# A change to a kernel

A Trainium2 kernel in raw Bass. Each change is traced through the code before it is run; then its result is given, and at the end why.

## The inputs

From the reference program:

~~~python
D_MODEL = 1024
BATCH = 1
SEQ = 512
DEPTH = 1
GRID_W = 64
CTX_LEN = 256
N_MIXERS = 2
N_CONV_LAYERS = (DEPTH + N_MIXERS - 1) // N_MIXERS
N_DELTA_LAYERS = DEPTH // N_MIXERS
CONV_WIDTH = 31
DN_HEADS = 8
DN_HEAD_DIM = D_MODEL // DN_HEADS
DN_SHORT_CONV = 5
DN_CHUNK = 64
N_DIRS = 2
DN_QKV = 3 * D_MODEL
DN_IN = 4 * D_MODEL + 2 * N_DIRS * DN_HEADS
FFN_HIDDEN = 4 * D_MODEL
EPS = 1e-6
DEPTH_2 = 2
N_DIFF_HEADS = 6
DIFF_HEAD_DIM = 64
DIFF_V_DIM = 2 * DIFF_HEAD_DIM
N_FOURIER_GROUPS = 4
FOURIER_GROUP_DIM = 64
ATTN_QK_W = N_DIFF_HEADS * 2 * DIFF_HEAD_DIM
ATTN_V_W = N_DIFF_HEADS * DIFF_V_DIM
FOURIER_W = N_FOURIER_GROUPS * FOURIER_GROUP_DIM
EVEN_IN_W = 2 * ATTN_QK_W + ATTN_V_W + FOURIER_W
EVEN_MIX_W = ATTN_V_W + FOURIER_W
CONV_K = 3
N_EXPERTS = 16
EC_CAPACITY_FACTOR = 2
D_EXPERT = 1024
ROPE_BASE = 10000.0
Q_BLOCK = 128
N_EVEN = (DEPTH_2 + 1) // 2
N_ODD = DEPTH_2 // 2
_drawn_inputs = setup_inputs
def setup_inputs(seed=0):
    out = dict(first_inputs(seed))
    for name, value in second_inputs(seed + 1).items():
        if name != "x":
            out[name + "_2"] = value
    return out
def setup_inputs(seed=0):
    import zlib
    import numpy as np
    out = dict(_drawn_inputs(seed))
    spreads = {}
    factors = {'norm1_g': 8.0,
     'norm2_g': 4.751,
     'conv_b_pw1': 8.0,
     'conv_b_dw': 6.403,
     'conv_ln_g': 8.0,
     'conv_ln_b': 8.0,
     'conv_b_pw2': 6.919,
     'norm_mix_2': 4.344,
     'norm_ffn_2': 5.709,
     'attn_q_norm_2': 8.0,
     'attn_k_norm_2': 8.0,
     'lam_q2_2': 3.125,
     'lam_k2_2': 2.686,
     'attn_subln_2': 8.0}
    for name, (base, spread) in spreads.items():
        noise = np.random.default_rng([zlib.crc32(name.encode()), seed]).standard_normal(out[name].shape)
        drawn = base * np.exp(spread * noise) if base else spread * noise
        out[name] = __import__('jax').numpy.asarray(drawn.astype(out[name].dtype))
    for name, factor in factors.items():
        out[name] = (out[name] * factor).astype(out[name].dtype)
    return out
~~~

## The kernel

This version passes the check below. Parts that the changes do not touch are left out, as marked.

~~~python
from contextlib import ExitStack
import numpy as np
import concourse.bass as bass
from concourse import mybir
F32 = mybir.dt.float32
ALU = mybir.AluOpType
ACT = mybir.ActivationFunctionType
AX = mybir.AxisListType
P = 128
D = 1024
DT = D // P
N = 512
NT = N // P
# ... lines 14 to 29 left out
PAIRS = E // 2
H = N // 2
# ... lines 32 to 50 left out
COL = {}
# ... lines 52 to 74 left out
        at, w = KCOL[name]
# ... lines 76 to 100 left out
def block_kernel(nc, A, out):
# ... lines 102 to 111 left out
    def add(src, release, slot=None):
# ... lines 113 to 117 left out
        a, part = divmod(rnd, 3)
# ... lines 119 to 140 left out
    for half in range(2):
# ... lines 142 to 191 left out
    for part, half in UNITS:
# ... lines 193 to 206 left out
    for n, (src, slot) in enumerate(stream):
# ... lines 208 to 220 left out
    with ExitStack() as ctx:
        def sb(name, shape, dt=F32):
            return ctx.enter_context(nc.sbuf_tensor(name, shape, dt))
        S = {}
# ... lines 225 to 227 left out
        psum = ctx.enter_context(nc.psum_tensor("psum", [P, 8, 512], F32))
        STAT, MISC = 6, 7
        SCATTER = (6, 7, 4)
        ring = sb("ring", [P, RING * BLK])
        xT = sb("xT", [P, DT, N])
        hT = sb("hT", [P, DT, N])
        arena = sb("arena", [P, 12288])
        K = sb("K", [P, KW])
        vecT = sb("vecT", [P, 5 * P + TAPS])
        cpad = sb("cpad", [P, DT, 32])
        mod_rows = sb("mod_rows", [P, N])
        mod_raw = sb("mod_raw", [P, 9, 2, 16])
        modv = sb("modv", [P, 4, 48])
        gain = sb("gain", [P, 8, DT])
        gain1 = sb("gain1", [P, DT])
        sq = sb("sq", [P, 2, N])
        rms = sb("rms", [P, N])
# ... lines 245 to 250 stand in the diff
        lam_in = sb("lam_in", [P, 4, HD])
        lam_pr = sb("lam_pr", [P, HD])
        lam = sb("lam", [P, 6])
        rw = sb("rw", [P, 2, DT, E])
        small = sb("small", [P, 32])
        logits = sb("logits", [P, NT, E])
        aff = sb("aff", [P, NT, E])
        pos = sb("pos", [P, NT, E])
        top8 = sb("top8", [E, 8])
        def const(name):
            at, w = KCOL[name]
            return K[:, at:at + w]
        ident, cos, sin = const("ident"), const("cos"), const("sin")
# ... lines 264 to 288 left out
        taps = [buf[:, :, :].rearrange("p a b -> p (a b)").rearrange("p (g c i) -> p g c i", g=ROUNDS, c=SHIFTS)
                for buf in (sq, tmp)]
# ... lines 291 to 293 left out
        hid = carve(arena, 0, 16, N)
        ctx_tok = carve(ring, 0, CT, D)
# ... lines 296 to 301 stand in the diff
        x_ms, x_rms, x_inv = (carve(ntok, 16 + 8 * m, 2, NT) for m in range(3))
        c_ms, c_rms, c_inv = (ntok[:, 40 + 2 * m:42 + 2 * m] for m in range(3))
        x_sum = [carve(arena, 10240 + N * m, N) for m in range(2)]
        x_sq = [sq[:, 0, :], sq[:, 1, :], tmp[:, 0, :], tmp[:, 1, :], carve(arena, 11264, N), carve(arena, 11776, N)]
        def mod_acc(s, q):
            if s % 2 == 0:
                return carve(arena, 10240, 4, N)[:, q, :]
            return (tmp if q < 2 else sq)[:, q % 2, :]
# ... lines 310 to 331 left out
        hsum3 = hT[:, 0:4, H:N]
# ... lines 333 to 347 left out
        for name in (
            "vec_in", "taps_in", "x_in", "ctx_in", "const_in", "const_rest", "small_in", "stored",
            "tile_done", "act_free", "dve_free", "act_link", "dve_link", "pool_link", "pads_zero",
# ... lines 351 to 356 stand in the diff
            "qk_stat", "qk_rms", "qk_normed", "qk_rot", "qk_done",
            "scores", "score_half", "neg_max", "probs", "sum_sq", "attn_ready", "attn_turned", "aT_sb", "pv_done", "o_in", "o_stat", "o_ms",
# ... lines 359 to 363 left out
            "hsum_ready", "wsum_ready", "part_done", "m1_copied", "part_read", "conv3_done", "mixed_ready",
        ):
            sem(name)
        FREE = {"act": S["act_free"], "dve": S["dve_free"]}
        def emptied(t0):
            return lambda j: (FREE[tile_free[t0 + j][0]], tile_free[t0 + j][1])
        def moe_added(layer, j):
            return S["acc_added"], 8 * (PAIRS * (layer + 1) - 1) + j + 2
# ... lines 372 to 375 left out
        def w_quarter(slot, r, c):
            return slot_ap(slot)[:, 4 * r:4 * r + 4, H * c:H * c + H]
# ... lines 378 to 389 left out
        def arrived(eng, n):
            slot, value = landed_at[n]
            eng.wait_ge(landed[slot], value)
# ... lines 393 to 400 stand in the diff
        def rows(eng, dst, src, landing="vec_in"):
# ... lines 402 to 404 left out
        def _(sp):
            def load(n):
                src, slot = stream[n]
                if prev_of[n] is not None:
# ... lines 409 to 482 left out
        def _(pool):
# ... lines 484 to 489 left out
            pool.memset(eps[:, :], EPS).then_inc(S["pads_zero"], 1)
            pool.memset(one[:, :], 1.0).then_inc(S["pads_zero"], 1)
            pool.memset(arena[:, 0:2 * UREP], 0.0).then_inc(S["pads_zero"], 1)
            def mod_bias(rnd):
                a, r = divmod(rnd, 3)
                pool.wait_ge(S["mod_raw_ready"], rnd + 1 if rnd < 3 else rnd + 2)
                bias = vecT[:, COL[f"b_mod{a}"] + 16 * r:COL[f"b_mod{a}"] + 16 * r + 16]
                slots = [1, 2] if rnd == 3 else [(0, 1, 3)[a]]
                for m, v in enumerate(slots):
                    ins = pool.tensor_tensor(modv[:, v, 16 * r:16 * r + 16], mod_raw[:, rnd, m, :], bias, ALU.add)
                    if v == slots[-1]:
                        ins.then_inc(S["mod_ready"], 1)
                    else:
# ... lines 503 to 513 stand in the diff
                    else:
                        pool.tensor_tensor(rms[:, :], rms[:, :], sq[:, g % 2, :], ALU.add).then_inc(S["sq_used"], 1)
                    pool.wait_ge(S["sq_used"], g + 1)
            made = []
            def make_gain(n, v, part, g):
                if made:
                    pool.wait_ge(S["gains"], made[-1])
                link(pool.tensor_scalar(gain1[:, :], modv[:, v, part:part + 8], 1.0, None, ALU.add))
                made.append(len(made) + 1)
                pool.tensor_tensor(gain[:, n, :], gain1[:, :], vecT[:, COL[g[0]] + g[1]:COL[g[0]] + g[1] + 8],
                                   ALU.mult).then_inc(S["gains"], 1)
# ... lines 525 to 528 left out
            pool.tensor_copy(feature_w[:, :, 0], const("ones_d")[:, 0:DT]).then_inc(S["feature_w"], 1)
# ... lines 530 to 535 left out
            for m, j in enumerate(PE_CONV):
                if m >= 2:
                    pool.wait_ge(S["tile_done"], T_CV[PE_CONV[m - 2]] + 1)
                elif m == 0:
                    pool.wait_ge(*emptied(T_TAPS)(0))
                    pool.wait_ge(S["sq_used"], DT)
# ... lines 542 to 556 left out
                    pool.tensor_tensor(gain[:, 2, :], gain[:, 2, :], final_g, ALU.mult).then_inc(S["gains"], 1)
# ... lines 558 to 592 left out
        def _(act):
# ... lines 594 to 604 left out
            for m, name in enumerate(("attn_q_norm_2", "attn_k_norm_2")):
# ... lines 606 to 609 left out
            def link(ins):
                link_n[0] += 1
                ins.then_inc(S["act_link"], 1)
# ... lines 613 to 619 stand in the diff
                    act.activation(sq[:, g % 2, 0:width], src[:, j, :], ACT.Square).then_inc(S["sq_ready"], 1)
            def root(n, width=N):
                act.wait_ge(S["sq_used"], DT * n + DT)
                if n:
# ... lines 624 to 629 stand in the diff
                    act.activation(dst[:, j, :], dst[:, j, :], func, bias=bias[:, j:j + 1]).then_inc(S["h_ready"], 1)
            def mod_row(s):
                act.wait_ge(S["mod_row"], s + 1)
                act.activation(mod_rows[:, :], psum[:, MISC, :], ACT.Copy, scale=1.0 if s < 3 else float(P))\
# ... lines 634 to 651 left out
            def pw1(j):
                for m, dst in enumerate((glu_s, glu_a)):
# ... lines 654 to 660 left out
                    act.activation(dst[:, j % 2, :], psum[:, t % 6, :], ACT.Sigmoid if m == 0 else ACT.Identity,
                                   bias=vecT[:, col:col + 1]).then_inc(FREE["act"], 1)
# ... lines 663 to 670 left out
            def conv_out(j):
                t = T_CV[j]
                act.wait_ge(S["tile_done"], t + 1)
                act.activation(cv[:, j, :], psum[:, t % 6, :], ACT.Identity,
                               bias=vecT[:, COL["b_dw"] + j:COL["b_dw"] + j + 1]).then_inc(FREE["act"], 1)
# ... lines 676 to 687 left out
            act.activation(tmp[:, 0, :], psum[:, STAT, :], ACT.Copy).then_inc(S["mean_sb"], 1)
# ... lines 689 to 693 left out
            act.wait_ge(S["gains"], 2)
            for j in range(DT):
                t = T_PW2 + j
                act.wait_ge(S["tile_done"], t + 1)
                if j >= 2:
                    act.wait_ge(S["x_pw2"], j - 1)
# ... lines 700 to 707 stand in the diff
                    p, turned, x = evacs.pop(0)
                    if turned:
# ... lines 710 to 712 left out
            def m1_copy(unit, t, part):
                act.wait_ge(S["mlp_part"], part)
                if unit:
                    act.wait_ge(FREE["dve"], tile_free[t - 1][1])
                act.activation(um, bank_pair(t + 1), ACT.Copy).then_inc(S["mlp_m1"], 1)
            def hid_square(dst, src, freed=None):
# ... lines 719 to 724 left out
                act.activation(dst, dst, ACT.Square).then_inc(S["hid_ready"], 1)
            for half in range(2):
                for v in range(4):
                    t, unit, at = T_W1[half] + 4 * v, 6 * half + v, 56 * half + 7 * v
# ... lines 729 to 731 left out
                    act.wait_ge(S["mlp_read"], 2 * unit + 2)
# ... lines 733 to 750 left out
            def x_square(dst, tile, lo, n, weighted):
                src = xT[:, tile:tile + n, lo:lo + (H if n == 2 else N)]
                if n == 1:
                    ins = act.activation(dst, xT[:, tile, :], ACT.Square,
                                         scale=vecT[:, COL["final_g"] + tile:COL["final_g"] + tile + 1] if weighted else 1.0)
                elif not weighted:
                    ins = act.activation(dst.rearrange("p (i n) -> p i n", i=2), src, ACT.Square)
                else:
                    for i in range(2):
                        ins = act.activation(dst[:, H * i:H * i + H], src[:, i, :], ACT.Square,
                                             scale=vecT[:, COL["final_g"] + tile + i:COL["final_g"] + tile + i + 1])
# ... lines 762 to 790 left out
            for m in range(4):
# ... lines 792 to 794 left out
                for i in range(2):
                    j = 2 * m + i
                    ins = act.activation(hcT[:, j, :], psum[:, (T_C + m) % 6, NC * i:NC * i + NC], ACT.Identity,
                                         scale=gain[:, 3, j:j + 1], bias=modv[:, 2, j:j + 1])
# ... lines 799 to 834 left out
            def exps(it):
# ... lines 836 to 839 left out
                for m in range(2):
                    act.activation(prob[:, 2 * b + m, :], score_set(b)[:, m, :], ACT.Exp,
                                   bias=small[:, 28 + 2 * b + m:29 + 2 * b + m],
# ... lines 843 to 854 left out
            def values_out(p):
# ... lines 856 to 858 left out
                act.activation(sq[:, 0, 0:256], psum[:, 7, 0:256], ACT.Square).then_inc(S["o_in"], 1)
# ... lines 860 to 882 left out
            def logit_parts(layer):
                act.wait_ge(S["logit_parts"], layer + 1)
                act.activation(tmp[:, 0, :], psum[:, MISC, :], ACT.Copy).then_inc(S["logit_parts_sb"], 1)
            squares(FFN0, xT, emptied(T_WO), js=range(DT - 1))
# ... lines 887 to 893 stand in the diff
                    if m == 2:
                        act.wait_ge(S["logits_ready"], layer + 1)
                        act.activation(aff[:, :, :], logits[:, :, :], ACT.Exp).then_inc(S["soft_exp"], 1)
                    half, tt = divmod(m, NT)
                    act.wait_ge(S["tile_done"], t + 1)
                    act.activation(quarters(h_tok[:, tt, half * N:(half + 1) * N]),
                                   psum[:, t % 6, :].rearrange("s (p k) -> s p k", k=4), ACT.Copy)\
                        .then_inc(FREE["act"], 1)
            def experts(layer):
                def xs_half(n):
                    act.wait_ge(S["gathered"], 2 * n + 1)
                    for fj in range(4):
                        ins = act.activation(xsT[:, fj, :], psum[:, 6, fj * P:(fj + 1) * P], ACT.Identity,
                                             bias=affine_rows[:, 2 * layer + 1, 0, fj:fj + 1],
                                             scale=affine_rows[:, 2 * layer, 0, fj:fj + 1])
# ... lines 909 to 924 left out
                first = PAIRS * layer
# ... lines 926 to 934 left out
                last = first + PAIRS - 1
                gsel_turned(last)
                turned(last)
# ... lines 938 to 947 stand in the diff
                if u:
# ... lines 949 to 961 left out
        def _(pe):
# ... lines 963 to 967 left out
            def dense(t, w, col, src, kts, width=N, start=True, stop=True, ready=None):
                bank = psum[:, t % 6, :]
                for k in range(kts):
                    if ready is not None:
                        pe.wait_ge(*(ready(k) if callable(ready) else (S[ready[0]], ready[1] + k + 1)))
# ... lines 973 to 975 left out
            def turn_tile(t, parts, ready=None):
                bank = begin(t)
                if ready is not None:
                    pe.wait_ge(*ready)
                for m, (src, p) in enumerate(parts):
                    w = src.shape[-1]
                    ins = pe.transpose(bank[0:w, m * P:m * P + p], src, ident[0:p, 0:p])
                ins.then_inc(S["tile_done"], 1)
            def norm_stat(n, width=N, js=range(DT)):
                for j in js:
                    if n and j == 0:
                        pe.wait_ge(S["rms_ready"], n)
                    g = DT * n + j
                    pe.wait_ge(S["sq_ready"], g + 1)
# ... lines 990 to 1019 stand in the diff
                    if layer == 0:
                        pe.wait_ge(S["o_ready"], HEADS)
                pe.wait_ge(*emptied((T_WO, T_OO)[layer])(js[-1]))
                for j in js:
                    q = j % 4
                    ins = pe.matmul(psum[32 * q:32 * q + E, MISC, :], rw_gain[:, layer, j, :], xT[:, j, :],
                                    start=j < 4, stop=j >= 3, skip_group_check=True)
                if js[-1] == DT - 2:
# ... lines 1028 to 1045 left out
            def x_stat(src, tile, tts, w, last=False):
                for m, tt in enumerate(tts):
# ... lines 1048 to 1051 left out
                    else:
                        ins = pe.matmul(at, src[:, P * m:P * m + P], feature_w[:, tile, :], start=False, stop=last,
                                        skip_group_check=True)
# ... lines 1055 to 1114 left out
            def pw1(j):
                w = arrived(pe, B_PW1[j // 2])
                for m in range(2):
                    t = T_PW1[j] + m
                    begin(t)
                    dense(t, w[m], (j % 2) * P, lambda k: hT[:, k, :], DT,
                          ready=("h_ready", 0) if j == 0 and m == 0 else None).then_inc(S["tile_done"], 1)
            def conv(j):
# ... lines 1123 to 1128 left out
                for g in range(ROUNDS):
                    for c in range(SHIFTS):
                        ins = pe.matmul(bank[32 * c:32 * c + 32, :, :], taps[m % 2][:, g, c, :],
                                        u[:, c, :, SHIFTS * g:SHIFTS * g + SEG], start=g == 0, stop=g == ROUNDS - 1,
                                        skip_group_check=True)
# ... lines 1134 to 1140 left out
            for m in range(4):
# ... lines 1142 to 1146 left out
                if m == 2:
                    pe.wait_ge(S["rms_ready"], 1)
# ... lines 1149 to 1162 left out
            norm_stat(LN)
            mod_gemv(2)
            for j in range(DT):
                if j == 1:
                    mod_turn(2)
                t = T_PW2 + j
                begin(t)
# ... lines 1170 to 1180 stand in the diff
            def after(slot):
                if slot in SUM_AFTER:
# ... lines 1183 to 1185 left out
            def w1_unit(half, v):
                b, t, unit, at = 8 * half + v, T_W1[half] + 4 * v, 6 * half + v, 56 * half + 7 * v
                slot = stream[B_W[b]][1]
# ... lines 1189 to 1197 stand in the diff
                pe.wait_ge(S["mlp_wsum"], 3 * b + 1)
                product(t + 3, s1, t1[0], True).then_inc(S["mlp_part"], 1)
# ... lines 1200 to 1203 left out
                product(t, s2, t2[0], True).then_inc(S["tile_done"], 1)
                after(at + 2)
                begin(t + 2)
                pe.wait_ge(S["mlp_tsum"], 12 * half + 3)
# ... lines 1208 to 1213 stand in the diff
                pe.wait_ge(S["mlp_wsum4"], b + 1)
                pe.wait_ge(S["mlp_read"], 2 * unit + 1)
                product(t + 2, w_quarter(slot, 1, 1), t4[0]).then_inc(S["tile_done"], 1)
                after(at + 5)
                pe.wait_ge(S["mlp_read"], 2 * unit + 2)
                product(t + 3, s4, hT[:, 4:8, H:N]).then_inc(S["tile_done"], 1)
                after(at + 6)
            def w2_unit(half, nh):
                t, unit, at, ts = T_W2[half] + 4 * nh, 6 * half + 4 + nh, 56 * half + 28 + 14 * nh, 12 * half + 4
# ... lines 1223 to 1226 left out
                for kq in range(2):
# ... lines 1228 to 1230 left out
                    if kq:
                        ins.then_inc(S["mlp_part"], 1)
                    after(at + kq)
                begin(t + 3)
                for kq in range(2):
                    pe.wait_ge(S["mlp_tsum"], ts + 1 + 2 * kq)
                    pe.wait_ge(S["mlp_wsum"], 3 * bs[kq] + 1)
                    product(t + 3, sums[kq][0], t1[kq], kq == 0).then_inc(S["mlp_part"], 1)
# ... lines 1239 to 1398 left out
            def values(p):
# ... lines 1400 to 1403 left out
                for k in range(6):
                    ins = pe.matmul(psum[:, 7, 0:256], vtok[:, k, h * P:(h + 1) * P],
                                    aT[:, k, 256 * half:256 * half + 256], start=k == 0, stop=k == 5,
                                    skip_group_check=True)
                ins.then_inc(S["pv_done"], 1)
            def values_stat(p):
                pe.wait_ge(S["o_in"], 2 * p + 2)
                pe.wait_ge(S["sum_sq"], 2 * p + 2)
                for q in range(4):
                    it = 2 * p + q // 2
                    at = psum[32 * q:32 * q + 32, 7, 0:64]
                    pe.matmul(at, const("ones_v")[:, 0:32], sq[:, 0, 64 * q:64 * q + 64], start=True, stop=False,
                              skip_group_check=True)
# ... lines 1417 to 1465 left out
            for j in range(DT):
# ... lines 1467 to 1470 left out
                    project(j, (0, 1, 2, 3, 4, 5))
# ... lines 1472 to 1481 stand in the diff
                        turn_tile(T_AFF[layer], [(aff[:, tt, :], P) for tt in range(NT)],
                                  ready=(S["aff_ready"], layer + 1))
                    half, tt = divmod(m, NT)
                    turn_tile(T_H[layer][m], [(xT[:, 4 * half + j, tt * P:(tt + 1) * P], P) for j in range(4)])
# ... lines 1486 to 1493 left out
            def experts(layer):
# ... lines 1495 to 1558 left out
                first = PAIRS * layer
                gather(first, 0)
                gather(first, 1)
                pe.wait_ge(S["a_ready"], 2 * first + 1)
# ... lines 1563 to 1575 left out
                last = first + PAIRS - 1
                products(PAIRS - 1, 2, 2, xsT, "up")
                pe.wait_ge(S["acc_added"], 8 * last + 1)
                turn_gsel(last)
                turn_half(last, 0)
                turn_half(last, 1)
                down(PAIRS - 1, last)
                scatter(last)
# ... lines 1584 to 1591 stand in the diff
            for u in range(len(UNITS)):
                t = T_U[u]
# ... lines 1594 to 1602 stand in the diff
                pe.wait_ge(S["wsum_ready"], 4 * u + 1)
                product(t + 3, wsum[3 * u % 4], hsum1, True).then_inc(S["part_done"], 1)
                begin(t)
                if u == 0:
                    pe.wait_ge(S["hsum_ready"], 2)
                pe.wait_ge(S["wsum_ready"], 4 * u + 3)
# ... lines 1609 to 1619 stand in the diff
                product(t + 3, wsum[(3 * u + 2) % 4], hT[:, 4:8, H:N]).then_inc(S["tile_done"], 1)
            for j in range(DT):
# ... lines 1622 to 1624 left out
                dense(t, w, (j % 4) * P, lambda k: mixed[:, k, :], DT,
                      ready=mixed_at if j == 0 else None).then_inc(S["tile_done"], 1)
# ... lines 1627 to 1636 stand in the diff
                half, tt = divmod(m, NT)
                if tt == 0:
                    pe.wait_ge(*moe_added(1, (5, 7)[half]))
                turn_tile(T_OUT + m, [(xT[:, 4 * half + j, tt * P:(tt + 1) * P], P) for j in range(4)])
        @block.vector
        def _(dve):
# ... lines 1643 to 1647 left out
            def scale(n, src, dst, gains, width=N, made=0):
                if n:
                    dve.wait_ge(S["scaled"], DT * SCALES[n])
                dve.wait_ge(S["rms_ready"], n + 1)
                link(dve.reciprocal(rstd[:, 0:width], rms[:, 0:width]))
                if made:
                    dve.wait_ge(S["gains"], made)
                for j in range(DT):
# ... lines 1656 to 1661 stand in the diff
            def w_sums_13(b):
                arrived(dve, B_W[b])
# ... lines 1664 to 1666 left out
                dve.tensor_tensor(a21, a11, a21, ALU.subtract).then_inc(S["mlp_wsum"], 1)
            def w_sums_2(b):
                s1, s2, s4 = mlp_sums(b)
                dve.wait_ge(S["mlp_wsum"], 3 * b + 1)
                dve.tensor_tensor(s2, s1, parts(b)[0], ALU.subtract).then_inc(S["mlp_wsum"], 1)
            def w_sums_4(b):
                s1, s2, s4 = mlp_sums(b)
                dve.wait_ge(S["mlp_wsum"], 3 * b + 3)
                dve.tensor_tensor(s4, parts(b)[1], s2, ALU.subtract).then_inc(S["mlp_wsum4"], 1)
            def vec(name, off=0):
                return vecT[:, COL[name] + off:COL[name] + off + 8]
            def add_to_x(t, g, j):
                dve.wait_ge(S["tile_done"], t + 1)
                dve.scalar_tensor_tensor(out=xT[:, j, :], in0=psum[:, t % 6, :], scalar=g[:, j:j + 1],
                                         in1=xT[:, j, :], op0=ALU.mult, op1=ALU.add).then_inc(FREE["dve"], 1)
# ... lines 1682 to 1684 left out
            for j in range(DT):
                dve.wait_ge(S["tile_done"], T_X + j + 1)
                dve.tensor_copy(xT[:, j, :], psum[:, (T_X + j) % 6, :]).then_inc(FREE["dve"], 1)
# ... lines 1688 to 1743 left out
            for j in range(DT):
                dve.tensor_tensor(cv[:, j, :], cv[:, j, :], tmp[:, 0, :], ALU.subtract).then_inc(S["centered"], 1)
            dve.wait_ge(S["centered"], DT)
            scale(LN, cv, hT, vec("ln_g"))
            for j in range(DT):
                dve.wait_ge(FREE["act"], tile_free[T_PW2 + j][1])
                dve.tensor_tensor(xT[:, j, :], xT[:, j, :], tmp[:, j % 2, :], ALU.add).then_inc(S["x_pw2"], 1)
                if j == 5:
                    dve.wait_ge(S["mod_row"], 3)
                    w_sums_13(0)
# ... lines 1754 to 1760 stand in the diff
                                         scale=1.0, scalar=0.0, op0=ALU.mult, op1=ALU.add,
                                         accum_out=lam[:, m:m + 1]).then_inc(S["lam_sum"], 1)
                dve.wait_ge(S["lam_sum"], m + 1)
            def mod_step(x):
# ... lines 1765 to 1771 left out
                if k == 0:
                    if x == 0:
                        dve.wait_ge(S["sq_used"], DT * NORM2 + DT)
# ... lines 1775 to 1788 left out
            def act_sums(tsum, b11, b21, b12, b22, dst, which):
                for m in which:
# ... lines 1791 to 1793 left out
                    dve.tensor_tensor(out_, a, b, ALU.subtract).then_inc(S["mlp_tsum"], 1)
            def h_parts(half, which):
                base = 12 * half
                act_sums({1: base + 1, 2: base + 2}, hT[:, 0:4, 0:H], hT[:, 4:8, 0:H], hT[:, 0:4, H:N], hT[:, 4:8, H:N],
                         (t1[0], t2[0], t3_h, t4[0]), which)
# ... lines 1799 to 1802 left out
            def gated_to_x(value, at, lo, incs=(None, None)):
                for i in range(2):
                    j = at + i
                    ins = dve.scalar_tensor_tensor(out=xT[:, j, lo:lo + H], in0=value[:, i, :], scalar=modv[:, 0, 40 + j:41 + j],
                                                   in1=xT[:, j, lo:lo + H], op0=ALU.mult, op1=ALU.add)
                    if incs[i] is not None:
# ... lines 1809 to 1823 stand in the diff
                if not last:
                    dve.wait_ge(S["mlp_part"], 22 * half + 3 * v + 2)
# ... lines 1826 to 1828 left out
                dve.wait_ge(S["mlp_m1"], unit + 1)
                dve.tensor_tensor(um, um, bank_pair(t), ALU.add).then_inc(FREE["dve"], 1)
                if last:
# ... lines 1832 to 1837 left out
                dve.wait_ge(S["mlp_part"], 22 * half + 3 * v + 3)
                dve.wait_ge(*emptied(t)(0))
                dve.tensor_tensor(u3, um, bank_pair(t + 2), ALU.add).then_inc(S["mlp_read"], 1)
                dve.wait_ge(S["mlp_read"], 2 * unit + 1)
# ... lines 1842 to 1852 left out
            def w2_outputs(half, nh):
                t, unit, part = T_W2[half] + 4 * nh, 6 * half + 4 + nh, 22 * half + 12 + 5 * nh
# ... lines 1855 to 2064 left out
            def experts(layer):
# ... lines 2066 to 2106 left out
                first = PAIRS * layer
# ... lines 2108 to 2124 left out
                last = first + PAIRS - 1
# ... lines 2126 to 2132 left out
            def w_sums(u):
# ... lines 2134 to 2136 left out
                a11, a12, a21, a22 = (w_quarter(slot, r, c) for r, c in ((0, 0), (1, 0), (0, 1), (1, 1)))
                dve.tensor_tensor(s1, a21, a22, ALU.add).then_inc(S["wsum_ready"], 1)
                dve.tensor_tensor(a21, a11, a21, ALU.subtract).then_inc(S["wsum_ready"], 1)
                dve.wait_ge(S["wsum_ready"], 4 * u + 1)
                dve.tensor_tensor(s2, s1, a11, ALU.subtract).then_inc(S["wsum_ready"], 1)
                dve.wait_ge(S["wsum_ready"], 4 * u + 3)
                dve.tensor_tensor(s4, a12, s2, ALU.subtract).then_inc(S["wsum_ready"], 1)
# ... lines 2144 to 2157 stand in the diff
                    for k in range(3):
                        at = COL["w_conv3"] + 8 * k + 4 * half + i
# ... lines 2160 to 2164 left out
            def unit_out(u):
# ... lines 2166 to 2174 left out
                dve.wait_ge(S["part_done"], 3 * u + 3)
# ... lines 2176 to 2207 left out
                else:
                    dve.wait_ge(FREE["act"], tile_free[t + 1][1])
# ... lines 2210 to 2216 stand in the diff
            for j in range(DT):
                add_to_x(T_OO + j, modv[:, 3, 16:24], j)
            route_all(1)
            experts(1)
            for m in range(8):
                half, tt = divmod(m, NT)
                t = T_OUT + m
                dve.wait_ge(S["tile_done"], t + 1)
                dve.tensor_copy(out_tok[:, tt, half * N:(half + 1) * N], psum[:, t % 6, :]).then_inc(FREE["dve"], 1)
# ... lines 2226 to 2245 left out
~~~

## The check

Each version is built for the chip and then run in the instruction-level simulator with its race detector on. The run must end, and the outputs must be finite and agree with the reference within bounds. A version can fail by a data race, a semaphore race, a deadlock, NaN or inf, wrong values, a read of memory that it has not written, or a refusal by the build. The simulator fills memory that was never written with NaN and refuses most reads of bytes that still belong to an earlier tile.

## Change 1, to the kernel above

~~~diff
--- before.py
+++ after.py
@@ -245,6 +245,7 @@
         rstd = sb("rstd", [P, N])
         tmp = sb("tmp", [P, 2, N])
         eps = sb("eps", [P, 1])
+        n_tok = sb("n_tok", [P, 2, NT])
         ntok = sb("ntok", [P, 48])
         one = sb("one", [P, 1])
         gqk = sb("gqk", [P, 3])
@@ -296,6 +297,7 @@
         t1, t2, t4 = ([carve(ring, 2048 * m + 1024 * kq, 4, H) for kq in range(2)] for m in range(3))
         t3_h = t1[1]
         mlp_sum = [carve(ring, 6144 + 1024 * m, 4, H) for m in range(2)] + [carve(arena, 8192 + 1024 * m, 4, H) for m in range(2)]
+        late_sq = [tmp[:, 0, :], tmp[:, 1, :], rstd[:, :]]
         um = carve(K, KCOL["cos"][0], 2, H)
         u3 = carve(rstd, 0, 2, H)
         feature_w = carve(ntok, 0, DT, 2)
@@ -351,6 +353,7 @@
             "tap_pad", "taps_ready", "c_silu", "mod_part", "w2_half", "mod_row",
             "mod_row_sb", "mod_turned", "mod_raw_ready", "mod_ready",
             "sq_ready", "sq_used", "rms_ready", "scaled", "h_ready",
+            "n_ms", "n_inv", "n_wide", "half_scaled", "half_ready", "late_sq",
             "u_base", "u_ready", "u_spread", "u_own", "conv_done", "mean_done", "mean_sb", "centered",
             "x_pw2", "gains", "hid_ready", "mlp_wsum", "mlp_wsum4", "mlp_tsum", "mlp_part", "mlp_m1", "mlp_read",
             "x_mlp", "rope_in", "feature_w", "x_sq", "x_sq_used", "x_ms", "x_ms_sb", "x_rms", "x_inv", "x_wide", "x_scaled", "c_ms", "c_rms", "c_inv", "ctx_scaled", "ctx_ready", "lam_sum", "lam_exp", "qk_in",
@@ -393,8 +396,11 @@
             return slot_like(slot, stream[n][0])
         NORM1, LN, NORM2, FFN0, MIX1, FFN1 = range(6)
         MIX0 = "mix0"
-        BIASED = {NORM1: 0, LN: 1, NORM2: 2, MIX0: 3, MIX1: 4}
-        SCALES = {NORM1: 0, LN: 1, NORM2: 2, MIX0: 3, FFN0: 4, MIX1: 4, FFN1: 5}
+        BIASED = {NORM1: 0, LN: 1, MIX0: 2}
+        SCALES = {NORM1: 0, LN: 1, NORM2: 2, MIX0: 2, FFN0: 3, MIX1: 3, FFN1: 3}
+        IN_HALVES = {NORM2: 0, MIX1: 1}
+        HALF_ORDER = [(j, half) for js, half in ((0, 0), (0, 1), (4, 1), (4, 0)) for j in range(js, js + 4)]
+        SUMMED = {NORM2: DT - 1, FFN0: DT - 1, MIX1: 5, FFN1: DT - 1}
         ROUTED = (FFN0, FFN1)
         ROUTE_GAIN = (4, 6)
         ROUTE_MOD = (1, 3)
@@ -503,11 +509,13 @@
                         link(ins)
                 pool.wait_ge(S["mod_ready"], rnd + 1)
             def sum_squares(n, heads=False):
-                for j in range(1, DT - 1):
-                    g = DT * n + j
+                for j in range(1, SUMMED[n]):
+                    g = DT * n + j - (DT - SUMMED[MIX1] if n > MIX1 else 0)
                     pool.wait_ge(S["sq_ready"], g + 1)
                     if j == 1:
                         pool.wait_ge(S["scaled"], DT * SCALES[n])
+                        if n > MIX1:
+                            pool.wait_ge(S["n_ms"], 1)
                         if heads:
                             pool.wait_ge(S["o_ready"], HEADS)
                         pool.tensor_tensor(rms[:, :], sq[:, 0, :], sq[:, 1, :], ALU.add).then_inc(S["sq_used"], 2)
@@ -613,7 +621,7 @@
                 act.wait_ge(S["act_link"], link_n[0])
             def squares(n, src, ready, width=N, js=range(DT)):
                 for j in js:
-                    g = DT * n + j
+                    g = DT * n + j - (DT - SUMMED[MIX1] if n > MIX1 else 0)
                     act.wait_ge(*ready(j))
                     if g >= 2:
                         act.wait_ge(S["sq_used"], g - 1)
@@ -624,6 +632,22 @@
                     act.wait_ge(S["scaled"], DT * SCALES[n])
                 act.activation(rms[:, 0:width], psum[:, STAT, 0:width], ACT.Sqrt, bias=eps[:, 0:1])\
                     .then_inc(S["rms_ready"], 1)
+            def late_squares(ready):
+                for j in range(SUMMED[MIX1], DT):
+                    act.wait_ge(*ready(j))
+                    act.activation(late_sq[j - SUMMED[MIX1]], xT[:, j, :], ACT.Square).then_inc(S["late_sq"], 1)
+            def token_root(n):
+                if n == NORM2:
+                    act.wait_ge(S["sq_used"], DT * NORM2 + DT)
+                else:
+                    act.wait_ge(S["n_ms"], 1)
+                act.activation(n_tok[:, 0, :], psum[:, STAT, 0:NT], ACT.Sqrt, bias=eps[:, 0:1])\
+                    .then_inc(S["rms_ready"], 1)
+            def shift_halves(n, bias):
+                for at, (j, half) in enumerate(HALF_ORDER):
+                    act.wait_ge(S["half_scaled"], 16 * IN_HALVES[n] + at + 1)
+                    h = hT[:, j, H * half:H * half + H]
+                    act.activation(h, h, ACT.Identity, bias=bias[:, j:j + 1]).then_inc(S["half_ready"], 1)
             def shift(n, dst, bias, func=ACT.Identity):
                 for j in range(DT):
                     act.wait_ge(S["scaled"], DT * SCALES[n] + j + 1)
@@ -700,8 +724,8 @@
                 act.activation(tmp[:, j % 2, :], psum[:, t % 6, :], ACT.Identity, bias=gain[:, 7, j:j + 1],
                                scale=modv[:, 0, 16 + j:17 + j]).then_inc(FREE["act"], 1)
                 squares(NORM2, xT, lambda j: (S["x_pw2"], j + 1), js=[j])
-            root(NORM2)
-            shift(NORM2, hT, modv[:, 0, 24:32])
+            token_root(NORM2)
+            shift_halves(NORM2, modv[:, 0, 24:32])
             evacs = sorted([(p, 0, x) for p, x in SUM_AFTER.items()] + [(p, 1, x) for p, x in TURN_AFTER.items()])
             def mods_before(slot):
                 while evacs and evacs[0][0] + 1.3 < slot:
@@ -887,7 +911,7 @@
             logit_parts(0)
             squares(FFN0, xT, emptied(T_WO), js=[DT - 1])
             def softmax(layer):
-                act.wait_ge(S["sq_used"], DT * ROUTED[layer] + DT)
+                act.wait_ge(S["sq_used"], DT * ROUTED[layer] + DT - (DT - SUMMED[MIX1] if layer else 0))
                 act.activation(tok[:, 0, :], psum[:, STAT, 0:NT], ACT.Sqrt, bias=eps[:, 0:1]).then_inc(S["rms_ready"], 1)
                 act.activation(tok[:, 2, 0:1], one[:, 0:1], ACT.Exp)
                 for m, t in enumerate(T_H[layer]):
@@ -938,10 +962,11 @@
                 y_half(last)
             softmax(0)
             experts(0)
-            squares(MIX1, xT, lambda j: moe_added(0, j))
-            root(MIX1)
+            squares(MIX1, xT, lambda j: moe_added(0, j), js=range(SUMMED[MIX1]))
+            late_squares(lambda j: moe_added(0, j))
+            token_root(MIX1)
             act.wait_ge(S["mod_ready"], 9)
-            shift(MIX1, hT, modv[:, 3, 0:8])
+            shift_halves(MIX1, modv[:, 3, 0:8])
             for u, (part, half) in enumerate(UNITS):
                 t = T_U[u]
                 act.wait_ge(S["part_done"], 3 * u + 1)
@@ -990,30 +1015,34 @@
                     ins = pe.matmul(psum[:, STAT, 0:width], const("ones_d"), sq[:, g % 2, 0:width], start=j == 0,
                                     stop=j == DT - 1)
                     ins.then_inc(S["sq_used"], 1)
-            def summed_stat(n, part):
-                g = DT * n + DT - 1
+            def token_sums(src, start, stop):
+                for tt in range(NT):
+                    ins = pe.matmul(psum[:, STAT, tt:tt + 1], src[:, tt * P:(tt + 1) * P], const("ones_d")[:, 0:1],
+                                    start=start and tt == 0, stop=stop, skip_group_check=True)
+                return ins
+            def token_stat(n, part):
+                g = DT * n + DT - 1 - (DT - SUMMED[MIX1] if n > MIX1 else 0)
                 if part == 0:
                     pe.wait_ge(S["rms_ready"], n)
                     pe.wait_ge(S["sq_used"], g)
-                    pe.matmul(psum[:, STAT, :], const("ones_d"), rms[:, :], start=True, stop=False)
+                    token_sums(rms[:, :], True, False)
                 else:
                     pe.wait_ge(S["sq_ready"], g + 1)
-                    pe.matmul(psum[:, STAT, :], const("ones_d"), sq[:, g % 2, :], start=False, stop=True)\
-                        .then_inc(S["sq_used"], 1)
-            def token_stat(layer, part):
-                n = ROUTED[layer]
-                g = DT * n + DT - 1
-                if part == 0:
-                    pe.wait_ge(S["rms_ready"], n)
-                    pe.wait_ge(S["sq_used"], g)
-                else:
-                    pe.wait_ge(S["sq_ready"], g + 1)
-                src = sq[:, g % 2, :] if part else rms[:, :]
+                    token_sums(sq[:, g % 2, :], False, True).then_inc(S["sq_used"], 1)
+            def late_stat():
+                pe.wait_ge(S["rms_ready"], MIX1)
+                for m, src in enumerate(late_sq):
+                    pe.wait_ge(S["late_sq"], m + 1)
+                    token_sums(src, m == 0, False)
+                pe.wait_ge(S["sq_used"], DT * MIX1 + SUMMED[MIX1])
+                token_sums(rms[:, :], False, True).then_inc(S["n_ms"], 1)
+            def token_widen(n):
+                pe.wait_ge(S["n_inv"], IN_HALVES[n] + 1)
                 for tt in range(NT):
-                    ins = pe.matmul(psum[:, STAT, tt:tt + 1], src[:, tt * P:(tt + 1) * P], const("ones_d")[:, 0:1],
-                                    start=part == 0 and tt == 0, stop=part == 1, skip_group_check=True)
-                if part:
-                    ins.then_inc(S["sq_used"], 1)
+                    ins = pe.matmul(psum[:, MISC, tt * P:(tt + 1) * P], n_tok[:, 1, tt:tt + 1].to_broadcast([P, P]), ident,
+                                    start=True, stop=True, skip_group_check=True)
+                    if tt % 2:
+                        ins.then_inc(S["n_wide"], 1)
             def raw_logits(layer, js):
                 if js[0] == 0:
                     pe.wait_ge(S["router_gain"], layer + 1)
@@ -1170,11 +1199,14 @@
                 w = arrived(pe, B_PW2[j // 4])
                 dense(t, w, (j % 4) * P, lambda k: hT[:, k, :], DT,
                       ready=("h_ready", 8) if j == 0 else None).then_inc(S["tile_done"], 1)
-            for part in range(2):
-                summed_stat(NORM2, part)
-            def product(t, w, src, first=False):
+            token_stat(NORM2, 0)
+            token_stat(NORM2, 1)
+            token_widen(NORM2)
+            def product(t, w, src, first=False, ready=None):
                 for i in range(2):
                     for k in range(4):
+                        if ready is not None and i == 0:
+                            pe.wait_ge(S["half_ready"], 16 * IN_HALVES[ready] + k + 1)
                         ins = pe.matmul(psum[:, t % 6, H * i:H * i + H], w[:, k, P * i:P * i + P], src[:, k, :],
                                         start=first and i == 0 and k == 0, stop=True, skip_group_check=True)
                 return ins
@@ -1189,9 +1221,8 @@
                 s1, s2, s4 = mlp_sums(b)
                 arrived(pe, B_W[b])
                 begin(t + 1)
-                if unit == 0:
-                    pe.wait_ge(S["h_ready"], 8 * BIASED[NORM2] + 4)
-                product(t + 1, w_quarter(slot, 0, 0), hT[:, 0:4, 0:H], True).then_inc(S["mlp_part"], 1)
+                product(t + 1, w_quarter(slot, 0, 0), hT[:, 0:4, 0:H], True, NORM2 if unit == 0 else None)\
+                    .then_inc(S["mlp_part"], 1)
                 after(at)
                 begin(t + 3)
                 pe.wait_ge(S["mlp_tsum"], 12 * half + 1)
@@ -1208,6 +1239,8 @@
                 product(t + 2, w_quarter(slot, 0, 1), t3_h, True).then_inc(S["mlp_part"], 1)
                 after(at + 3)
                 pe.wait_ge(S["mlp_m1"], unit + 1)
+                if unit == 0:
+                    pe.wait_ge(S["half_ready"], 16)
                 product(t + 1, w_quarter(slot, 1, 0), hT[:, 4:8, 0:H]).then_inc(S["tile_done"], 1)
                 after(at + 4)
                 pe.wait_ge(S["mlp_tsum"], 12 * half + 4)
@@ -1472,10 +1505,10 @@
                 if j == 5:
                     raw_logits(0, (0, 1, 2, 3))
             raw_logits(0, (4, 5, 6))
-            token_stat(0, 0)
+            token_stat(FFN0, 0)
             join_logits(0, 0)
             join_logits(0, 1)
-            token_stat(0, 1)
+            token_stat(FFN0, 1)
             def route(layer):
                 for m in range(8):
                     if m == 2:
@@ -1584,8 +1617,8 @@
             route(0)
             experts(0)
             pe.wait_ge(*moe_added(0, DT - 2))
-            for part in range(2):
-                summed_stat(MIX1, part)
+            late_stat()
+            token_widen(MIX1)
             oo = FIRST
             def mixed_at(k):
                 return S["mixed_ready"], k // 4 + 1
@@ -1594,9 +1627,8 @@
                 slot = stream[oo + u][1]
                 arrived(pe, oo + u)
                 begin(t + 1)
-                if u == 0:
-                    pe.wait_ge(S["h_ready"], 8 * BIASED[MIX1] + 4)
-                product(t + 1, w_quarter(slot, 0, 0), hT[:, 0:4, 0:H], True).then_inc(S["part_done"], 1)
+                product(t + 1, w_quarter(slot, 0, 0), hT[:, 0:4, 0:H], True, MIX1 if u == 0 else None)\
+                    .then_inc(S["part_done"], 1)
                 begin(t + 3)
                 if u == 0:
                     pe.wait_ge(S["hsum_ready"], 1)
@@ -1609,11 +1641,15 @@
                 product(t, wsum[(3 * u + 1) % 4], hsum2, True).then_inc(S["tile_done"], 1)
                 begin(t + 2)
                 if u == 0:
-                    pe.wait_ge(S["hsum_ready"], 4)
+                    pe.wait_ge(S["hsum_ready"], 3)
                 product(t + 2, w_quarter(slot, 0, 1), hsum3, True).then_inc(S["part_done"], 1)
                 pe.wait_ge(S["m1_copied"], u + 1)
+                if u == 0:
+                    pe.wait_ge(S["half_ready"], 32)
                 product(t + 1, w_quarter(slot, 1, 0), hT[:, 4:8, 0:H]).then_inc(S["tile_done"], 1)
                 pe.wait_ge(S["part_read"], 2 * u + 1)
+                if u == 0:
+                    pe.wait_ge(S["hsum_ready"], 4)
                 product(t + 2, w_quarter(slot, 1, 1), hsum4).then_inc(S["tile_done"], 1)
                 pe.wait_ge(S["wsum_ready"], 4 * u + 4)
                 pe.wait_ge(S["part_read"], 2 * u + 2)
@@ -1627,10 +1663,10 @@
                 if j == 5:
                     raw_logits(1, (0, 1, 2, 3))
             raw_logits(1, (4, 5, 6))
-            token_stat(1, 0)
+            token_stat(FFN1, 0)
             join_logits(1, 0)
             join_logits(1, 1)
-            token_stat(1, 1)
+            token_stat(FFN1, 1)
             route(1)
             experts(1)
             for m in range(8):
@@ -1656,6 +1692,16 @@
                     ins = dve.scalar_tensor_tensor(out=dst[:, j, :], in0=src[:, j, :], scalar=gains[:, j:j + 1],
                                                    in1=rstd[:, 0:width], op0=ALU.mult, op1=ALU.mult)
                     ins.then_inc(S["scaled"], 1)
+            def token_inverse(n):
+                dve.wait_ge(S["rms_ready"], n + 1)
+                dve.reciprocal(n_tok[:, 1, :], n_tok[:, 0, :]).then_inc(S["n_inv"], 1)
+            def scale_halves(n, gains, first, last):
+                for at in range(first, last):
+                    j, half = HALF_ORDER[at]
+                    dve.wait_ge(S["n_wide"], 2 * IN_HALVES[n] + half + 1)
+                    dve.scalar_tensor_tensor(out=hT[:, j, H * half:H * half + H], in0=xT[:, j, H * half:H * half + H],
+                                             scalar=gains[:, j:j + 1], in1=psum[:, MISC, H * half:H * half + H],
+                                             op0=ALU.mult, op1=ALU.mult).then_inc(S["half_scaled"], 1)
             def parts(b):
                 slot = stream[B_W[b]][1]
                 return [w_quarter(slot, r, c) for r, c in ((0, 0), (1, 0), (0, 1), (1, 1))]
@@ -1754,7 +1800,8 @@
                     w_sums_2(0)
                 if j == 6:
                     w_sums_4(0)
-            scale(NORM2, xT, hT, gain[:, 1, :], made=3)
+            token_inverse(NORM2)
+            dve.wait_ge(S["gains"], 3)
             dve.wait_ge(S["small_in"], 16 * 6)
             for m in range(2):
                 dve.tensor_tensor_reduce(out=lam_pr[:, :], in0=lam_in[:, 2 * m, :], in1=lam_in[:, 2 * m + 1, :],
@@ -1809,15 +1856,19 @@
                         ins.then_inc(incs[i], 1)
                     elif i:
                         link(ins)
+            scale_halves(NORM2, gain[:, 1, :], 0, 9)
+            dve.wait_ge(S["half_ready"], 8)
+            h_parts(0, (1,))
+            scale_halves(NORM2, gain[:, 1, :], 9, 16)
             def w1_outputs(half, v):
                 b, t, unit = 8 * half + v, T_W1[half] + 4 * v, 6 * half + v
                 last = v == 3
                 n = W1_STEPS[half][v]
                 if unit == 0:
-                    dve.wait_ge(S["h_ready"], 8 * BIASED[NORM2] + 4)
-                    h_parts(0, (1,))
-                    dve.wait_ge(S["h_ready"], 8 * BIASED[NORM2] + 8)
-                    h_parts(0, (2, 3, 4))
+                    dve.wait_ge(S["half_ready"], 12)
+                    h_parts(0, (2, 3))
+                    dve.wait_ge(S["half_ready"], 16)
+                    h_parts(0, (4,))
                 else:
                     mod_steps(5)
                 w_sums_13(b + 1)
@@ -2144,14 +2195,18 @@
             def h_sums():
                 b11, b21 = hT[:, 0:4, 0:H], hT[:, 4:8, 0:H]
                 b12, b22 = hT[:, 0:4, H:N], hT[:, 4:8, H:N]
-                dve.wait_ge(S["h_ready"], 8 * BIASED[MIX1] + 4)
+                scale_halves(MIX1, gain[:, 5, :], 0, 9)
+                dve.wait_ge(S["half_ready"], 24)
                 dve.tensor_tensor(hsum1, b12, b11, ALU.subtract).then_inc(S["hsum_ready"], 1)
-                dve.wait_ge(S["h_ready"], 8 * BIASED[MIX1] + 8)
+                scale_halves(MIX1, gain[:, 5, :], 9, 13)
+                dve.wait_ge(S["half_ready"], 28)
                 dve.wait_ge(S["hsum_ready"], 1)
                 dve.tensor_tensor(hsum2, b22, hsum1, ALU.subtract).then_inc(S["hsum_ready"], 1)
+                dve.tensor_tensor(hsum3, b22, b12, ALU.subtract).then_inc(S["hsum_ready"], 1)
+                scale_halves(MIX1, gain[:, 5, :], 13, 16)
+                dve.wait_ge(S["half_ready"], 32)
                 dve.wait_ge(S["hsum_ready"], 2)
                 dve.tensor_tensor(hsum4, b21, hsum2, ALU.subtract).then_inc(S["hsum_ready"], 1)
-                dve.tensor_tensor(hsum3, b22, b12, ALU.subtract).then_inc(S["hsum_ready"], 1)
             def shortconv(half):
                 for i in range(4):
                     acc = mixed[:, 4 * half + i, :]
@@ -2210,7 +2265,7 @@
             link(dve.memset(zpad[:, :, 0:1], 0.0))
             link(dve.memset(zpad[:, :, N + 1:N + 2], 0.0))
             w_sums(0)
-            scale(MIX1, xT, hT, gain[:, 5, :])
+            token_inverse(MIX1)
             h_sums()
             for u in range(len(UNITS)):
                 unit_out(u)
~~~

### Trace

1. The hunks in order.
- New SBUF `n_tok` [P,2,NT], 32 bytes a partition.
- `late_sq` = `tmp[:,0]`, `tmp[:,1]`, `rstd`.
- Semaphores n_ms, n_inv, n_wide, half_scaled, half_ready, late_sq.
- BIASED, SCALES renumbered; IN_HALVES, HALF_ORDER, SUMMED added.
- Pool `sum_squares`: range to SUMMED[n], offset 3 for n > MIX1, extra wait on n_ms.
- ACT `squares`, `token_root`, `late_squares`, `shift_halves`, `softmax`.
- PE `token_sums`, `token_stat`, `late_stat`, `token_widen` (STAT bank 6, MISC bank 7), `product`, unit-0 waits.
- DVE `token_inverse`, `scale_halves`, reordered h_parts and h_sums.

2. Counter arithmetic. NORM1=0, LN=1, NORM2=2, FFN0=3, MIX1=4, FFN1=5. `scaled` gains 8 from each `scale`: NORM1, LN, MIX0 if it still uses that counter. Before, SCALES ran NORM1 0, LN 1, NORM2 2, MIX0 3, FFN0 4, MIX1 4, FFN1 5, so MIX0 contributed 8 and FFN0 none. After, NORM2 and MIX1 contribute none: MIX0 2, FFN0 3, MIX1 3, FFN1 3. Consistent. `h_ready`: NORM1 0, LN 1, MIX0 2; the PW2 wait of 8 is printed and matches LN with base 8 only if it counts k+1 from 8. Consistent.

3. `sq_ready` and `sq_used`. For MIX1, g runs 32 to 36; FFN1 then has g = 40 + j - 3 = 37 + j. Thus 37 contiguous with 36. Pool for MIX1: j in 1..4, SUMMED 5; increments 2 at j=1 and 1 each at j=2..4, total 5, giving sq_used 37 = 32+5. `late_stat` waits for DT*4+5 = 37. For FFN1, part 0 waits g = 40+7-3 = 44: 37 + 7 = 44. Part 1 brings 45; softmax waits 40+8-3 = 45. NORM2: Pool j 1..6 gives 7, PE adds 1, so 24; `token_root` waits 16+8 = 24. Consistent.
The parity of sq buffers changes: does Pool's j=1 still add sq 0 and sq 1? FFN1 g=37 uses buffer 1 for j=0, g=38 buffer 0 for j=1; the sum reads both, so order is immaterial. For j=2, g=39 is buffer 1 on both sides. ACT waits sq_used g-1: g=39 needs 38, but the pair adds two, 37 to 39. Closed.

4. Does Pool's in-loop wait `pool.wait_ge(S["sq_used"], g + 1)` agree? At FFN1 j=1, g+1 = 39 and the count is 39. Pool overwrites `rms` at FFN1 after n_ms ≥ 1, which the PE's read of rms in `late_stat` posts. At MIX1, Pool overwrites rms whose former reader was FFN0's `token_stat` part 0. Its wait is now scaled 24, reached by MIX0 long before. sq_ready 34, though, follows ACT's `squares(MIX1)` behind moe_added(0,·), which follows softmax's sq_used wait 32, after the part 1 matmul that comes after part 0 on the PE. Closed. For FFN0, Pool waits for scaled 24 and for `o_ready` at HEADS before it writes rms.

5. For NORM2 itself: Pool writes rms after scaled 16, which LN's full scale reaches. Closed. Then rms holds the sum until PE's part 0; the next user of rms is MIX0's root, ACT. ACT's `root(MIX0)` is later than token_root, which waited for sq_used 24. Closed.

6. `rms_ready` numbering. NORM2 is n=2: token_inverse waits 3, MIX1 n=4: 5. Each norm adds one, with FFN0 from softmax and MIX0 apparently on its own counter ("x_rms"). The old `summed_stat` waited rms_ready n and root incremented once; unchanged.

7. STAT bank. NORM2 part 0 waits rms_ready ≥ 2, LN's root read done. start on the first column clears the bank's bits; columns 1..3 overwrite, then accumulate, as the Trainium skill's PSUM page states for first_mm. In `late_stat`, rms_ready ≥ 4 means softmax(0) finished reading STAT. But SCATTER=(6,7,4) and gathers use bank 6; PE waits moe_added(0, 6) first, whose value 8*(PAIRS-1)+8 covers scatter adds up to j=6. j=7's scatter bank: SCATTER cycles 6,7,4, so j=7 would land at index 1 (7 mod 3), bank 7 if the order is plain. That is MISC, touched only by token_widen, which follows n_inv, which follows token_root, which follows late_stat's wait on late_sq 3, which follows moe_added(0,7). Closed for MISC. Index 6 is bank 6, covered by the wait.
Is late_sq ordering on ACT legal? late_sq 0..2 are in-order on ACT, each waited.

8. `token_root(MIX1)` reads STAT after n_ms 1; the increment is on the last of in-order matmuls. For NORM2 the sq_used 24 comes on the last token_sums. After that ACT reads STAT; who writes STAT next? Post-NORM2 users, such as x_stat, wait on unseen lines; rms_ready remains available with its old count.

9. `late_sq` storage: tmp and rstd. At MIX1, tmp was last used by logit_parts(0): ACT wrote, PE read, before logits and everything of experts; moe_added follows. rstd: u3 is carved there and is read by the MLP, and scale(MIX0) uses it; both finish well before experts unless DVE's experts use rstd or tmp, which is in left-out lines. ACT writes late_sq[2] after moe_added(0,7), the last add of that layer on DVE. Afterwards, is rstd rewritten? The old `scale(MIX1)` wrote rstd at this very point, and that was on DVE, in its queue. The next writer of tmp on ACT is logit_parts(1), after late_stat by far. A Pool or DVE user of tmp in `shortconv` or `unit_out` is downstream of half_ready, hence of late_stat. But `w_sums(0)` and zpad memsets precede token_inverse on DVE: wsum buffers' storage is in unseen lines; four wsum buffers. Could wsum or zpad alias tmp or rstd? Before, tmp was free there and rstd was written by scale after w_sums(0); wsum[0] and wsum[1] live through scale, so they did not alias rstd. tmp stays undecided by print; a deliberate choice of tmp is only suggestive.

10. `token_widen`: lhsT is n_tok column broadcast [P,P], rhs ident: out[m,n] = Σ_k n_tok[k]·ident[k,n] = n_tok[n] on every m. Right. A zero-step free dimension of the stationary operand is an element step, legal in form. Each of four matmuls has start=True to disjoint columns; none accumulates, so cleared bits do no harm. n_wide increments at tt=1 and 3: 2 per norm; waits 2*IN+half+1: half 0 → 1, half 1 → 2.
A hazard: n_wide 1 lets DVE read MISC columns 0..255 while PE writes columns 256..511 of the same bank. The Trainium skill's PSUM page says a TensorE write and a VectorE read in the same bank and quadrant collide even at disjoint columns, with an error.
The first scale_halves at=0 waits n_wide ≥ 1, then reads `psum[:, MISC, 0:256]`. PE issues tt=2 and tt=3 right after tt=1, with no wait between. Is any ordering present? HALF_ORDER's first entries are (0,0),(1,0),(2,0),(3,0), half 0, so wait value 1 only. Nothing orders DVE's read against matmuls 2 and 3.

11. Does the passing code contain this pattern? The mod products copy MISC after completion. "w2_half" and "x_wide" may be similar, but their uses are not printed. The `bank_pair(t)` read in `w1_outputs` waits for a finished tile. Conv `psum[32*c...]` writes into quadrants are PE only. Step 7's hcT reads of `psum[:, (T_C+m)%6, ...]` wait tile_done. In `w1_unit`, DVE reads bank t+2 after mlp_part, and PE waits mlp_read before adding, which shows the kernel separating PE writes from DVE reads of one bank.

12. MISC at NORM2: mod rows use psum[:,MISC], read by ACT through mod_row_sb; after mod_turn(2) and its read by ACT the widen matmul writes MISC. mod_turn(2) at j==1 writes some bank, and its reader's completion precedes gain/mod use: gains≥... feeds h. The next MISC user in the MLP, an `after(at)` evacuation, first runs after product with half_ready 4; scale_halves reads MISC until at=15. after(0) could write MISC while DVE still reads if SUM_AFTER's earliest slot were small; that table is not printed.

13. Halves data flow. scale order: at 0..8 covers half 0 j0–3, half 1 j0–3, and (4,1). DVE waits half_ready 8, all j0–3, then h_parts(1), then at 9..15. half_ready 12 gives (4–7, half 1) for parts 2, 3; 16 gives half 0 for part 4. MIX1: 16+8=24, 28, 32. The PE's hsum counts: hsum1=1, hsum2=2, hsum3=3, hsum4=4. hsum3 is hT[:,0:4,H:N], that is b12 in place: hsum1 read b12 earlier and finished by the hsum_ready 1 wait. PE's first product reads half 0 only. Hsum4 waits hsum_ready 2. `hsum_ready` 3 could be met only by in-order DVE increments. Sound.
PE half_ready waits k+1 and 16+k+1 match (0..3, half 0). DVE waits are met by ACT, whose waits half_scaled are at+1; no cycle: at=8 is issued before the wait on 8.

14. Weighing. Counters and deadlock checks balance. The one unclosed access is in `token_widen`: matmuls tt=2,3 write MISC in all quadrants while DVE's first scale_halves reads of the same bank, allowed at n_wide 1. No line orders the two; DVE's read needs only the semaphore, while the two later matmuls follow without a gate. Whether the check counts disjoint columns in one bank as a conflict is the remaining doubt; the skill page calls it a collision. The forecast is a PSUM bank conflict between PE and DVE.

Verdict before the run: it fails with a data race (chance of passing: 30 in 100).

### Result

The version failed with a data race.

~~~text
PsumBankConflict: PSUM bank conflict (core 0): DVE READ(psum) and the earlier PE WRITE(psum) both use PSUM bank 7, partitions 0-31, and nothing orders them: the earlier instruction is PE instruction #534 and engine DVE is only synchronized with PE instructions through #532.
Prior Instruction I-2508 :  PE Matmult out=[dt.float32@psum_set+3968:[[4096, 128], [1, 128]]] in=[dt.float32@K_set:[[2016, 128], [1, 128]], dt.float32@n_tok_set+7:[[8, 128], [0, 128]]] start_tensor_calc=True stop_tensor_calc=True tile_size=(128, 128) tile_position=(0, 0)  update:S[n_wide]++1
Current Instruction I-6907 : DVE TensorScalarPtr wait:S[n_wide]>=1 out=[dt.float32@hT_set:[[4096, 128], [1, 256]]] in=[dt.float32@xT_set:[[4096, 128], [1, 256]], dt.float32@gain_set+8:[[64, 128], [1, 1]], dt.float32@psum_set+3584:[[4096, 128], [1, 256]]] op0=AluOpType.mult reverse0=False op1=AluOpType.mult reverse1=False apply_transpose=False is_tensor_scalar_addr=False is_scalar_tensor_tensor=True is_tensor_tensor_scan=False negate_second_output=False  update:S[half_scaled]++1
~~~

## Trying a fix

Step 10 found this fault. PE #534 is `token_widen`'s tt=3 matmul into bank 7 (MISC); `S[n_wide]>=1` covers PE only through #532. The first `scale_halves` read must wait for the second increment, in NORM2 and in MIX1 alike.

~~~diff
--- before.py
+++ after.py
@@ -1699,5 +1699,5 @@
                 for at in range(first, last):
                     j, half = HALF_ORDER[at]
-                    dve.wait_ge(S["n_wide"], 2 * IN_HALVES[n] + half + 1)
+                    dve.wait_ge(S["n_wide"], 2 * IN_HALVES[n] + 2)
                     dve.scalar_tensor_tensor(out=hT[:, j, H * half:H * half + H], in0=xT[:, j, H * half:H * half + H],
                                              scalar=gains[:, j:j + 1], in1=psum[:, MISC, H * half:H * half + H],
~~~

Every DVE read of MISC now follows all four widening matmuls. The totals are 2 for NORM2 and 4 for MIX1, so no wait exceeds its increments, and the PE needs nothing from DVE between them. What remains is risk from code the first fault hid: an early `after` slot writing MISC during `scale_halves`, or a left-out user of `tmp` or `rstd` meeting `late_sq`. Chance of passing: 66 in 100.

The patched version passed the check.

The run confirms the wait, 2 at NORM2 and 4 at MIX1, and shows no second fault; the patched version was not run on a chip. It cures the fault: the half-0 reads now come after tt=2 and tt=3. It gives up the overlap of those reads with the second half's widening, so the post at tt=1 releases no read by itself. The forecast's `after`, `tmp` and `rstd` risks were guesses at left-out lines.

## Why change 1 failed

The rule that decides the case is from the Trainium skill's PSUM page: a TensorE write and a VectorE read must not use one bank and quadrant at the same time, even at disjoint columns.

Before the change these norms let no engine read a PSUM bank while later writes of the same result were still to come. `summed_stat` posted its last `sq_used` on its last matmul, ACT's `root` read STAT only after that count, and DVE scaled from `rstd` in SBUF.

By the skill page a run on a chip would go wrong if the two overlap: PSUM_COLLISION and wrong data read. That timing was not run.

The trace in hindsight. The trace's forecast was right. Step 10 decided it: "PE issues tt=2 and tt=3 right after tt=1, with no wait between" covers the write in the message, and the step sets it against DVE's first read.

Step 5 is false in "ACT's `root(MIX0)`": `MIX0 = "mix0"`, and `root` computes `DT * n + DT`, which a string cannot pass through. Step 9 is false in "scale(MIX0) uses it" for the same reason: `scale` computes `n + 1` for its `rms_ready` wait. Step 11 is false in "Step 7's hcT reads": step 7 names no hcT, and the waits before that read are left out.

Step 7's SCATTER order, step 9's tmp and step 12's `SUM_AFTER` rested on unprinted lines. The patched version keeps those lines and still reads bank 7 through at=15, so in the simulator those doubts close.

To carry over. When one result is split so that a reader on another engine may start on its first half, check that the writes still to come go to another PSUM bank or other quadrants, or make the reader wait for the last of them, or make them wait for the reader; disjoint columns are not enough by the skill's PSUM page.
